# A change to a kernel

A Trainium2 kernel in Tile for eight cores. Each change is traced through the code before it is run; then its result is given, and at the end why.

## The inputs

From the reference program:

~~~python
D_MODEL = 1024
BATCH = 1
SEQ = 512
DEPTH = 2
CTX_LEN = 256
GRID_W = 64
N_EVEN = (DEPTH + 1) // 2
N_ODD = DEPTH // 2
EPS = 1e-6
RET_HEADS = 4
RET_HEAD_DIM = D_MODEL // 8
RET_W = RET_HEADS * RET_HEAD_DIM
RET_CHUNK = 128
ROPE_BASE = 10000.0
ROPE_PAIRS = (RET_HEAD_DIM // 8, 3 * RET_HEAD_DIM // 16, 3 * RET_HEAD_DIM // 16)
CONV_CH = D_MODEL // 2
CONV_K = 31
EVEN_IN = 4 * RET_W + 2 * CONV_CH
EVEN_MIX = RET_W + CONV_CH
POOL_CH = D_MODEL // 2
POOL_WINDOWS = (2, 4, 8, 16)
POOL_GROUPS = len(POOL_WINDOWS)
POOL_GC = POOL_CH // POOL_GROUPS
SG_CH = D_MODEL // 2
SG_GROUPS = 4
SG_GC = SG_CH // SG_GROUPS
SG_CHUNK = 128
ODD_IN = POOL_CH + 2 * SG_CH
ODD_MIX = POOL_CH + SG_CH
D_FF = ((8 * D_MODEL // 3 + 255) // 256) * 256
kernel_name = 'hybrid_retention_conformer_pool_gmlp_prefix_dit'
_first_inputs = setup_float32
_narrow_inputs = setup_float32
~~~

The reference program's inputs, by name, type and shape, before any split over the cores:

~~~text
x: bfloat16 [1, 512, 1024]
c: bfloat16 [1, 1024]
ctx: bfloat16 [1, 256, 1024]
c_ctx: bfloat16 [1024]
ada_w: bfloat16 [2, 1024, 6144]
ada_b: bfloat16 [2, 6144]
norm_w: bfloat16 [2, 2, 1024]
even_w_in: bfloat16 [1, 1024, 3072]
even_w_out: bfloat16 [1, 1024, 1024]
ret_decay_logit: bfloat16 [1, 2, 4]
conv_dw_w: bfloat16 [1, 31, 512]
conv_ln_w: bfloat16 [1, 512]
conv_ln_b: bfloat16 [1, 512]
odd_w_in: bfloat16 [1, 1024, 1536]
odd_w_out: bfloat16 [1, 1024, 1024]
pool_w: bfloat16 [1, 4, 128, 128]
pool_scale: bfloat16 [1, 512]
sg_ln_w: bfloat16 [1, 512]
sg_ln_b: bfloat16 [1, 512]
sg_w: bfloat16 [1, 4, 128, 128]
sg_b: bfloat16 [1, 4, 128]
ffn_w_gate: bfloat16 [2, 1024, 2816]
ffn_w_up: bfloat16 [2, 1024, 2816]
ffn_w_down: bfloat16 [2, 2816, 1024]
final_norm_w: bfloat16 [1024]
~~~

## The kernel

This version passes the check below. Parts that the changes do not touch are left out, as marked.

~~~python
import numpy as np
import ml_dtypes
import concourse.bass as bass
from concourse import mybir
BF = mybir.dt.bfloat16
F32 = mybir.dt.float32
AF = mybir.ActivationFunctionType
OP = mybir.AluOpType
G = [list(range(8))]
ALL = ("core_a", "core_b", "hbm")
EPS = 1e-6
POOL_WINDOWS = (2, 4, 8, 16)
def input_shard_spec():
    return {
        "ffn_w_gate": (None, None, ALL),
        "ffn_w_up": (None, None, ALL),
        "ffn_w_down": (None, ALL, None),
    }
def _rope_tables():
    l, lc = 512, 256
    pairs = (16, 24, 24)
    t = np.arange(l)
    xs = (np.full(l, float(lc)), (t // 64).astype(np.float64), (t % 64).astype(np.float64))
    cs = (np.arange(lc).astype(np.float64), np.zeros(lc), np.zeros(lc))
    def ang(ps):
        out = []
        for p, n in zip(ps, pairs):
            freq = 10000.0 ** (-np.arange(n) / n)
            out.append(p[:, None] * freq[None, :])
        return np.concatenate(out, axis=1)
# ... lines 31 to 35 left out
def _pool_tables():
    L = 512
    A = np.zeros((4, L, L))
# ... lines 39 to 48 left out
        g, sh = r // 2, r % 2
# ... lines 50 to 54 left out
def kernel(tc, ins, outs):
    nc = tc.nc
    V, A, GP, PE, SP = nc.vector, nc.scalar, nc.gpsimd, nc.tensor, nc.sync
# ... lines 58 to 72 left out
    ET = mybir.EngineType
# ... lines 74 to 79 left out
    ):
        cur = [P]
        def T(shape, dt, name):
            return cur[0].tile(shape, dt, name=name)
        def TP(shape, dt, name):
            return P.tile(shape, dt, name=name)
        pctr = [0]
        def PS(shape, dt=F32, b=None):
            if b is None:
                b = pctr[0] % 7
                pctr[0] += 1
            return PSP.tile(shape, dt, name="ps", tag=f"ps{b}")
        def bank(b=None):
            return PS([128, 512], b=b)
        def dep(i, on):
            tc.add_manual_dep(i.ins, on.ins.name, mybir.DependencyInfo(mybir.DependencyClass.Sync, mybir.DependencyReason.DATA), reason="dma order")
        bulk = []
        depth = [3]
        gate_on = [None]
        def bload(t, src):
            i = SP.dma_start(out=t, in_=src)
            if len(bulk) >= depth[0]:
                dep(i, bulk[-depth[0]])
            if gate_on[0] is not None:
                dep(i, gate_on[0])
                gate_on[0] = None
            bulk.append(i)
            return i
        def act(out, in_, func, **kw):
            return A.activation(out=out, in_=in_, func=func, **kw)
        def tt(out, a, b, op):
            return V.tensor_tensor(out=out, in0=a, in1=b, op=op)
        def ts(out, a, s1, op0, s2=None, op1=None):
            if op1 is None:
                return V.tensor_scalar(out=out, in0=a, scalar1=s1, scalar2=None, op0=op0)
            return V.tensor_scalar(out=out, in0=a, scalar1=s1, scalar2=s2, op0=op0, op1=op1)
        def stt(out, a, s1, b, op0, op1, **kw):
            return V.scalar_tensor_tensor(out=out, in0=a, scalar=s1, in1=b, op0=op0, op1=op1, **kw)
        LNEXP = "natural_log_exp_and_others"
# ... lines 119 to 128 left out
        ident = idp[:, 0, :]
# ... lines 130 to 140 left out
        ones = TP([128, 128], BF, "ones")
# ... lines 142 to 146 left out
        wbank = WPS.tile([128, 512], F32, name="wbank")
        def warm(n):
            for _ in range(n):
                PE.matmul(wbank[:], lhsT=ones[:], rhs=junk[:], start=True, stop=True)
        pid = nc.partition_id()
        hd = pid // 2
        sh = pid % 2
        ph = pid // 4
# ... lines 155 to 196 left out
        sgw = TP([128, 128], BF, "sgw")
        sgbr = TP([1, 128], BF, "sgbr")
        sglnb = TP([1, 128], BF, "sglnb")
        pown = TP([128, 2, 256], BF, "pown")
        phalo = TP([64, 256], BF, "phalo")
        plw = TP([128, 128], BF, "plw")
        def loads_tiny():
            SP.dma_start(out=sgbr[:], in_=ins["sg_b"][0][bass.ds(hd, 1), :])
            SP.dma_start(out=sglnb[:], in_=ins["sg_ln_b"][:, bass.ds(hd * 128, 128)])
            SP.dma_start(out=phalo[:], in_=halo_d[bass.ds(pid, 1)].rearrange("o p t -> (o p) t"))
            SP.dma_start(out=plw[:], in_=ins["pool_w"][0][bass.ds(hd, 1)].rearrange("o c d -> (o c) d"))
            bload(pown[:], own_d[bass.ds(pid, 1)].rearrange("o p b t -> (o p) b t"))
# ... lines 209 to 224 left out
        def loads_1b(a, b):
            for k in range(a, b, 2):
                bload(ada1[:, k:k + 2], adak[1][:, k:k + 2, bass.ds(pid * 768, 768)])
        def load_sgw():
            SP.dma_start(out=sgw[:], in_=ins["sg_w"][0][bass.ds(hd, 1)].rearrange("o q p -> (o q) p"))
        def load_ffn(i):
            wg_ = P.tile([128, 8, 352], BF, name=f"fwg{i}", tag="fwg")
            wu_ = P.tile([128, 8, 352], BF, name=f"fwu{i}", tag="fwu")
            wd_ = P.tile([128, 3, 1024], BF, name=f"fwd{i}", tag="fwd")
            for hf in range(2):
                for w_, nm in ((wg_, "ffn_w_gate"), (wu_, "ffn_w_up")):
                    bload(w_[:, 4 * hf:4 * hf + 4], ins[nm][i].rearrange("(k p) n -> p k n", p=128)[:, 4 * hf:4 * hf + 4])
            return wg_, wu_, wd_
        def load_down(i, wd_):
            bload(wd_[:, 0:2, :], ins["ffn_w_down"][i][0:256, :].rearrange("(k p) n -> p k n", p=128))
            bload(wd_[0:96, 2, :], ins["ffn_w_down"][i][256:352, :])
        def sigm(t, w):
            act(t, t, AF.Exp, scale=-1.0)
            act(t, t, AF.Ln, bias=w)
            act(t, t, AF.Exp, scale=-1.0)
# ... lines 245 to 249 left out
        V.tensor_copy(out=cs[:], in_=cps[:])
# ... lines 251 to 254 left out
        V.reciprocal(out=ce[:], in_=ce[:])
# ... lines 256 to 265 left out
        def sq_act(i):
            act(sqj[:], xt[:, i, :], AF.Square, accum_out=ssq[:, i:i + 1])
        def sq_dve(i):
            stt(sqv[:], xt[:, i, :], 1.0, xt[:, i, :], OP.mult, OP.mult, accum_out=ssq[:, i:i + 1])
        def rst_of(i):
            act(rst[:, i:i + 2], ssq[:, i:i + 2], AF.Ln, scale=1.0 / 1024, bias=epst[:])
            act(rst[:, i:i + 2], rst[:, i:i + 2], AF.Exp, scale=-0.5)
        def xnorm(i):
            ts(xn[:, i, :], xt[:, i, :], rst[:, i:i + 1], OP.mult)
# ... lines 275 to 284 left out
        V.tensor_copy(out=lgt[:], in_=lgb16[:])
# ... lines 286 to 298 left out
        V.tensor_copy(out=vA[:], in_=vAp[:])
# ... lines 300 to 309 left out
        ffn0 = load_ffn(0)
        with tc.collective(replica_groups=G, shared_outs=[modA[:]], sems=1) as cc:
            inc = cc.remote_dma_broadcast_einops(modA[:], modAs[:], remote_sem=cc.sems[0], repeat="R p j v -> S p R j v")
            cc.wait_inc(cc.sems[0], inc, acquire=[modA[:]])
        tpb = [PS([128, 2, 512], BF, b=3 + j) for j in range(4)]
        def xT(k, i):
            PE.transpose(tpb[k // 2][:, k % 2, 128 * i:128 * i + 128], xn[:, i, 128 * k:128 * k + 128], ident)
# ... lines 317 to 344 left out
        V.tensor_copy(out=cwT[:], in_=cwps[:])
# ... lines 346 to 359 left out
        def hqv(k):
            return hq[:, k, :, bass.ds(sh, 1), :].rearrange("p S o i -> p S (o i)")
        def v32(t):
            return t.rearrange("p (S i) -> p S i", i=32)
# ... lines 364 to 385 left out
        V.tensor_copy(out=U2[64:128, 14:526], in_=U2[0:64, 15:527])
# ... lines 387 to 408 left out
        def qtv(a):
            return ktv[:, a, :, bass.ds(sh, 1), :].rearrange("p S o i -> p S (o i)")
# ... lines 411 to 422 left out
        with tc.collective(replica_groups=G, shared_outs=[crecv[:]], sems=1) as cc:
            inc = cc.remote_dma_broadcast_einops(crecv[:], csend[:].rearrange("p (S t) -> p S t", t=32), remote_sem=cc.sems[0], rearrange="R p S t -> S p R t")
            cc.wait_inc(cc.sems[0], inc, acquire=[crecv[:]])
        for k in range(8):
            if k % 2 == 0:
# ... lines 428 to 430 left out
        def dview(j):
            src, s0 = (Ds, 384 - 128 * j) if j < 4 else (Dc, 128 - 128 * (j - 4))
            return src[:, s0:s0 + 512].rearrange("p (s u) -> p s u", u=64)[:, :, 0:32]
        vsb = T([128, 6, 128], BF, "vsb")
        ssb = T([128, 6, 256], BF, "ssb")
        def vmm(hf):
            vp_ = PS([128, 3, 128], b=5 if hf == 0 else 0)
            for i in range(3):
                for k in range(8):
                    c0 = (3 * hf + i) * 128
                    PE.matmul(vp_[:, i, :], lhsT=hT[:, k, c0:c0 + 128], rhs=wv[:, k, :], start=(k == 0), stop=(k == 7))
            return vp_
        def score(jj, b):
            sp_ = PS([128, 2, 256], b=b)
            for u in range(2):
                j = 2 * jj + u
                PE.matmul(sp_[:, u, :], lhsT=kro[:, 128 * j:128 * j + 128], rhs=qro[:], start=True, stop=True)
            return sp_
        def smul(jj, sp_):
            for u in range(2):
                j = 2 * jj + u
                tt(v32(ssb[:, j, :]), v32(sp_[:, u, :]), dview(j), OP.mult)
# ... lines 453 to 471 left out
        FB = [(0, 128), (128, 128), (256, 96)]
        def ffn_bias(l, wts, Bv):
            wg_, wu_, wd_ = wts
            bb = T([128, 8], BF, f"bb{l}")
            bs = TP([128, 6], F32, f"bs{l}")
            def prep():
                V.tensor_copy(out=bb[:], in_=Bv)
            def run():
                bps = PS([128, 6], b=2)
                for f, (f0, fn) in enumerate(FB):
                    for u, w in enumerate((wg_, wu_)):
                        for k in range(8):
                            PE.matmul(bps[0:fn, 2 * f + u:2 * f + u + 1], lhsT=w[:, k, f0:f0 + fn], rhs=bb[:, k:k + 1], start=(k == 0), stop=(k == 7))
                def fin():
                    V.tensor_copy(out=bs[:, 0:4], in_=bps[:, 0:4])
                    V.tensor_copy(out=bs[0:96, 4:6], in_=bps[0:96, 4:6])
                return fin
            return bs, prep, run
# ... lines 490 to 500 left out
        act(crs[:], cst2[:], AF.Ln, scale=1.0 / 512, bias=epst[:])
        act(crs[:], crs[:], AF.Exp, scale=-0.5)
        vBp = PS([128, 28], BF, b=5)
        PE.transpose(vBp[:], vecB[:], ident[0:28, 0:28])
        vB = TP([128, 28], F32, "vB")
        def mods_mm(name, w, nb, p_, ks, open_=False):
            for k in ks:
                for j in range(nb):
                    PE.matmul(p_[:, j:j + 1], lhsT=w[:, k, 128 * j:128 * j + 128], rhs=scT[:, k, 0:1], start=(k == 0 and j == 0), stop=(k == 7 and j == nb - 1), skip_group_check=True)
        def mods_add(name, p_, nb, vrow):
            s_ = T([128, nb], F32, name + "s")
            tt(s_[:], p_[:], vB[:, vrow:vrow + nb], OP.add)
            return s_
        def mods_ag(name, s_, nb):
            d_ = TP([128, 8, nb], F32, name)
            with tc.collective(replica_groups=G, shared_outs=[d_[:]], sems=1) as cc:
                inc = cc.remote_dma_broadcast_einops(d_[:], s_[:], remote_sem=cc.sems[0], repeat="R p j -> S p R j")
                cc.wait_inc(cc.sems[0], inc, acquire=[d_[:]])
            return d_[:].rearrange("p r j -> p (r j)")
        smul(2, s2_)
# ... lines 521 to 523 left out
        for j in range(6):
            PE.matmul(yps[:], lhsT=vsb[:, j, :], rhs=ssb[:, j, :], start=(j == 0), stop=(j == 5))
        V.tensor_copy(out=vB[:], in_=vBp[:])
        cpk = T([128, 4, 64], F32, "cpk")
        tt(gsl[:], gps, gz[:], OP.mult)
        for b in range(2):
            for sp in range(2):
                (V if b == 0 else GP).tensor_tensor(out=cpk[64 * b:64 * b + 64].rearrange("p c (t s) -> p c t s", s=2)[:, :, :, sp], in0=cce[64 * sp:64 * sp + 64].rearrange("p (c b) t -> p c b t", b=2)[:, :, b, :], in1=crs[64 * sp:64 * sp + 64].unsqueeze(1).to_broadcast([64, 4, 32]), op=OP.mult)
        sB = mods_add("modB", pB, 4, 2)
        mB = mods_ag("modB", sB, 4)
        csc = T([128, 4, 64], F32, "csc")
        csg = T([128, 4, 64], F32, "csg")
        ysq = T([128, 256], BF, "ysq")
        act(ysq[:], yps[:], AF.Square)
        for c in (2, 3):
            act(csc[:, c, :], cpk[:, c, :], AF.Identity, scale=vB[:, 12 + c:13 + c], bias=vB[:, 16 + c:17 + c])
        for c in (0, 1):
            ts(csc[:, c, :], cpk[:, c, :], vB[:, 12 + c:13 + c], OP.mult, vB[:, 16 + c:17 + c], OP.add)
        y2 = PS([128, 256], b=1)
        PE.matmul(y2[:], lhsT=ones[:], rhs=ysq[:], start=True, stop=True)
        yg = T([128, 256], F32, "yg")
        tt(yg[:], yps[:], gsl[:], OP.mult)
        ts(csg[:], csc[:], -40.0, OP.max)
        yr = T([128, 256], F32, "yr")
        act(yr[:], y2[:], AF.Ln, scale=1.0 / 128, bias=epst[:])
        act(csg[:], csg[:], AF.Exp, scale=-1.0)
        act(yr[:], yr[:], AF.Exp, scale=-0.5)
        rsend = T([128, 8, 32], BF, "rsend")
        ri = tt(rsend[:].rearrange("p S i -> p (S i)"), yg[:], yr[:], OP.mult)
        gate_on[0] = ri
        loads_1b(0, 6)
        def proj_first(w, rhs, ks, bks):
            ops_ = [PS([128, 4, 64], b=b) for b in bks]
            for n, k in enumerate(ks):
                for d in range(8):
                    PE.matmul(ops_[d // 4][:, d % 4, :], lhsT=w[:, k, 128 * d:128 * d + 128], rhs=rhs[:, k, :], start=(n == 0 and d % 4 == 0), stop=False, skip_group_check=True)
            return ops_
        mixT = T([128, 8, 64], BF, "mixT")
        rrecv = T([128, 8, 32], BF, "rrecv")
        with tc.collective(replica_groups=G, shared_outs=[rrecv[:]], sems=1) as cc:
            inc = cc.remote_dma_broadcast_einops(rrecv[:], rsend[:], remote_sem=cc.sems[0], rearrange="R p S t -> S p R t")
            cc.wait_inc(cc.sems[0], inc, acquire=[rrecv[:]])
        rrv = rrecv[:].rearrange("p (h s) i -> p h (s i)", s=2)
        act(csg[:], csg[:], AF.Ln, bias=onet[:])
        act(csg[:], csg[:], AF.Exp, scale=-1.0)
        tt(mixT[:, 4:8, :], csc[:], csg[:], OP.mult)
        xops = PS([128, 8, 64], BF, b=3)
        for k in range(8):
            PE.transpose(xops[:, k, :], xo[:, 128 * k:128 * k + 128], ident[0:64, 0:64])
        bs0, prep0, run0 = ffn_bias(0, ffn0, mB[:, 8:16])
        prep0()
        warm(2)
        x0 = TP([128, 8, 64], F32, "x0")
        act(x0[:], xops[:], AF.Copy)
        ops0 = proj_first(ewo, mixT, (4, 5, 6, 7), (0, 1))
        V.tensor_copy(out=mixT[:, 0:4, :], in_=rrv)
        def scale_vec(name, sc, nw):
            a = T([128, 8], F32, name)
            ts(a[:], sc, 1.0, OP.add)
            tt(a[:], a[:], nw, OP.mult)
            return a
        def bc(v, n, w=64):
            return v.unsqueeze(2).to_broadcast([128, n, w])
        def norm_begin(name, b):
            return PS([128, 65], b=b), P.tile([128, 8, 64], BF, name=name + "sq", tag="nsq")
        def norm_mm(st):
            for k in range(8):
                PE.matmul(st[0][:, 0:64], lhsT=ones[:], rhs=st[1][:, k, :], start=(k == 0), stop=(k == 7))
        def proj_second(name, ops_, w, rhs, ks, gate, xin, Av, b):
            x1 = TP([128, 8, 64], F32, name)
            xA = P.tile([128, 8, 64], BF, name=name + "A", tag="xA")
            st = norm_begin(name, b)
            for hh in range(2):
                for d in range(4 * hh, 4 * hh + 4):
                    for n, k in enumerate(ks):
                        PE.matmul(ops_[hh][:, d % 4, :], lhsT=w[:, k, 128 * d:128 * d + 128], rhs=rhs[:, k, :], start=False, stop=(n == 3 and d % 4 == 3), skip_group_check=True)
            for hh in range(2):
                a, b = 4 * hh, 4 * hh + 4
                for d in range(a, b):
                    stt(x1[:, d, :], ops_[hh][:, d % 4, :], gate[:, d:d + 1], xin[:, d, :], OP.mult, OP.add)
                tt(xA[:, a:b, :], x1[:, a:b, :], bc(Av[:, a:b], 4), OP.mult)
                act(st[1][:, a:b, :], x1[:, a:b, :], AF.Square)
            return x1, xA, st
        def ffn(l, hall, rall, bs, gate, wts, early, mid, inner, iouts):
            wg_, wu_, wd_ = wts
            rv = rall[:].rearrange("p r t -> p (r t)")
            if early is not None:
                early()
            warm(2)
            banks = [[bank(2 * f + u) for u in range(2)] for f in range(3)]
            for q in range(2):
                if q == 1 and mid is not None:
                    mid()
                for f, (f0, fn) in enumerate(FB):
                    for u, w in enumerate((wg_, wu_)):
                        for k in range(4 * q, 4 * q + 4):
                            PE.matmul(banks[f][u][0:fn, :], lhsT=w[:, k, f0:f0 + fn], rhs=hall[:, k].rearrange("p r t -> p (r t)"), start=(k == 0), stop=(k == 7))
            hid = cur[0].tile([128, 3, 512], BF, name=f"hid{l}", tag="hid")
            sl = cur[0].tile([128, 3, 512], BF, name=f"sl{l}", tag="sl")
            g1 = cur[0].tile([128, 3, 512], F32, name=f"g1{l}", tag="g1")
            u1 = cur[0].tile([128, 3, 512], F32, name=f"u1{l}", tag="u1")
            for f, (f0, fn) in enumerate(FB):
                tt(g1[0:fn, f, :], banks[f][0][0:fn, :], rv[0:fn], OP.mult)
                act(sl[0:fn, f, :], g1[0:fn, f, :], AF.Silu, bias=bs[0:fn, 2 * f:2 * f + 1])
                tt(u1[0:fn, f, :], banks[f][1][0:fn, :], rv[0:fn], OP.mult)
                stt(hid[0:fn, f, :], u1[0:fn, f, :], bs[0:fn, 2 * f + 1:2 * f + 2], sl[0:fn, f, :], OP.add, OP.mult)
            A.preload_act_table_set(LNEXP)
            rss = cur[0].tile([128, 8, 512], BF, name=f"rss{l}", tag="rss")
            PIECES = [(0, 2), (2, 4), (4, 6), (6, 7), (7, 8)]
            rsr = [cur[0].tile([128, 8, b - a, 64], BF, name=f"rsr{l}_{a}", tag=f"rsr{a}") for a, b in PIECES]
            dn = {}
            def d01(ds_):
                for d in ds_:
                    dn[d] = bank(d if d < 6 else d - 6)
                    for f in range(2):
                        PE.matmul(dn[d][:], lhsT=wd_[:, f, 128 * d:128 * d + 128], rhs=hid[:, f, :], start=(f == 0), stop=False)
            d01(range(0, 4))
            with tc.collective(replica_groups=G, shared_outs=[r[:] for r in rsr] + iouts, sems=11) as cc:
                for pc, (a, b) in enumerate(PIECES):
                    if pc > 1:
                        d01(range(a, b))
                    for d in range(a, b):
                        PE.matmul(dn[d][:], lhsT=wd_[0:96, 2, 128 * d:128 * d + 128], rhs=hid[0:96, 2, :], start=False, stop=True)
                    if b - a == 2:
                        act(rss[:, a, :], dn[a][:], AF.Copy, scale=gate[:, a:a + 1])
                        li = ts(rss[:, a + 1, :], dn[a + 1][:], gate[:, a + 1:a + 2], OP.mult)
                    elif a % 2 == 0:
                        act(rss[:, a, :], dn[a][:], AF.Copy, scale=gate[:, a:a + 1])
                    else:
                        li = ts(rss[:, a, :], dn[a][:], gate[:, a:a + 1], OP.mult)
                    inc = cc.remote_dma_broadcast_einops(rsr[pc][:], rss[:, a:b].rearrange("p d (S t) -> p d S t", t=64), remote_sem=cc.sems[pc], rearrange="R p d S t -> S p R d t")
                    cc.wait_inc(cc.sems[pc], inc, acquire=[rsr[pc][:]])
                inner(cc, PIECES, rsr, li)
        A01 = scale_vec("A01", mB[:, 16:24], vA[:, 8:16])
        x1, xA, st = proj_second("x1", ops0, ewo, mixT, (0, 1, 2, 3), mB[:, 0:8], x0, A01, 6)
        hall0 = TP([128, 8, 8, 64], BF, "hall")
        rall0 = TP([128, 8, 64], F32, "rall")
        rs0 = TP([128, 64], F32, "rs")
        def entry(xA, st, hall, rall, rs):
            warm(4)
            norm_mm(st)
            act(rs[:], st[0][:, 0:64], AF.Ln, scale=1.0 / 1024, bias=epst[:])
            ri_ = act(rs[:], rs[:], AF.Exp, scale=-0.5)
            A.preload_act_table_set("silu_and_others")
            with tc.collective(replica_groups=G, shared_outs=[hall[:], rall[:]], sems=3) as cc:
                for q in range(2):
                    inc = cc.remote_dma_broadcast_einops(hall[:, 4 * q:4 * q + 4], xA[:, 4 * q:4 * q + 4, :], remote_sem=cc.sems[q], repeat="R p k t -> S p k R t")
                    cc.wait_inc(cc.sems[q], inc, acquire=[hall[:, 4 * q:4 * q + 4]])
                inc = cc.remote_dma_broadcast_einops(rall[:], rs[:], remote_sem=cc.sems[2], repeat="R p t -> S p R t")
                cc.wait_inc(cc.sems[2], inc, acquire=[rall[:]])
            return ri_
        ri_ = entry(xA, st, hall0, rall0, rs0)
        fin0 = run0()
        pC = PS([128, 6], b=6)
        mods_mm("modC", ada1, 6, pC, range(0, 6), open_=True)
        fin0()
        epool.__exit__(None, None, None)
        lpool = tc.sbuf_pool(name="late", bufs=1, reuse_waits="tile")
        cur[0] = lpool.__enter__()
        owi = T([128, 8, 3, 128], BF, "owi")
        owo = T([128, 8, 1024], BF, "owo")
        owik = ins["odd_w_in"][0].rearrange("(k p) n -> p k n", p=128)
        owok = ins["odd_w_out"][0].rearrange("(k p) n -> p k n", p=128)
        def loads_2():
            for j, jj in enumerate((0, 2, 1)):
                bload(owi[:, :, j, :], owik[:, :, bass.ds(hd * 128 + 512 * jj, 128)])
        def loads_3():
            for k in (0, 2, 4, 6):
                bload(owo[:, k:k + 2, :], owok[:, k:k + 2, :])
        bbm = T([128, 8], BF, "bbm")
        bbw = T([128, 8, 128], BF, "bbw")
        A10 = T([128, 8], F32, "A10")
        A11 = T([128, 8], F32, "A11")
        x1A = T([128, 8, 64], F32, "x1A")
        mC = TP([128, 8, 6], F32, "modC")[:].rearrange("p r j -> p (r j)")
        wT = TP([128, 128], BF, "wT")
        mixs = TP([128, 2, 8, 64], BF, "mixs")
        GP.memset(mixs[:], 0.0)
        def mid0():
            mods_mm("modC", ada1, 6, pC, range(6, 8))
            sC = mods_add("modC", pC, 6, 6)
            mCt = mC.rearrange("p (r j) -> p r j", j=6)
            with tc.collective(replica_groups=G, shared_outs=[mCt], sems=1) as cc:
                inc = cc.remote_dma_broadcast_einops(mCt, sC[:], remote_sem=cc.sems[0], repeat="R p j -> S p R j")
                cc.wait_inc(cc.sems[0], inc, acquire=[mCt])
            GP.tensor_copy(out=bbm[:], in_=mC[:, 0:8])
            GP.tensor_copy(out=bbw[:], in_=mC[:, 0:8].unsqueeze(2).to_broadcast([128, 8, 128]))
            for a_, i_, v_ in ((A10, 8, 16), (A11, 32, 24)):
                GP.tensor_scalar(out=a_[:], in0=mC[:, i_:i_ + 8], scalar1=1.0, scalar2=None, op0=OP.add)
                GP.tensor_tensor(out=a_[:], in0=a_[:], in1=vA[:, v_:v_ + 8], op=OP.mult)
            GP.tensor_tensor(out=x1A[:], in0=x1[:], in1=bc(A10, 8), op=OP.mult)
        gate_on[0] = ri_
        depth[0] = 3
        loads_1b(6, 8)
        load_down(0, ffn0[2])
        load_sgw()
        loads_2()
        loads_tiny()
        loads_3()
        x2 = TP([128, 8, 64], F32, "x2")
        h1 = P.tile([128, 8, 64], BF, name="h1", tag="xA")
        nsq2 = T([128, 8, 2, 64], BF, "nsq2")
        rsx = T([128, 65], F32, "rsx")
        rsl = T([128, 65], F32, "rsl")
        rsall = T([128, 8, 65], F32, "rsall")
        bib = T([128, 257], F32, "bib")
        rws = T([1, 128], BF, "rws")
        tm = {}
        def inner0(cc, PCS, rsr, li):
            pre = PS([128, 512], b=6)
            for k in range(8):
                PE.matmul(pre[:, 0:256], lhsT=bbw[:, k, :], rhs=owi[:, k, 0:2, :], start=(k == 0), stop=(k == 7))
            for k in range(8):
                PE.matmul(pre[:, 256:257], lhsT=owi[:, k, 2, :], rhs=bbm[:, k:k + 1], start=(k == 0), stop=(k == 7))
            wtp = PS([128, 128], BF, b=2)
            PE.transpose(wtp[:], sgw[:], ident)
            act(bib[:], pre[:, 0:257], AF.Copy)
            act(wT[:], wtp[:], AF.Copy)
            st = PS([128, 65], b=6)
            sem = 5
            for pc, (a, b) in enumerate(PCS):
                sb_ = PS([128, b - a, 64], b=(3, 4, 5, 2, 3)[pc])
                for r in range(8):
                    PE.matmul(sb_[:], lhsT=ident, rhs=rsr[pc][:, r], start=(r == 0), stop=(r == 7))
                for d in range(a, b):
                    stt(h1[:, d, :], sb_[:, d - a, :], A10[:, d:d + 1], x1A[:, d, :], OP.mult, OP.add)
                inc = cc.remote_dma_broadcast_einops(hall0[:, a:b], h1[:, a:b, :], remote_sem=cc.sems[sem], repeat="R p k t -> S p k R t")
                cc.wait_inc(cc.sems[sem], inc, acquire=[hall0[:, a:b]])
                sem += 1
                tt(x2[:, a:b, :], sb_[:], x1[:, a:b, :], OP.add)
                act(nsq2[:, a:b], x2[:, a:b, :].unsqueeze(2).to_broadcast([128, b - a, 2, 64]), AF.Square)
            rwp = PS([1, 128], b=3)
            PE.matmul(rwp[:], lhsT=ones[:, 0:1], rhs=wT[:], start=True, stop=True)
            tm["t"] = PS([128, 256], b=0), PS([128, 256], b=1)
            tm["u"] = PS([128, 256], b=4)
            tm["h"] = PS([64, 128], b=5)
            tok = hall0[:].rearrange("p k r t -> p k (r t)")
            def inp(pc):
                a, b = PCS[pc]
                for k in range(a, b):
                    f, l_ = (k == 0), (k == 7)
                    for blk in range(2):
                        PE.matmul(tm["t"][blk][:], lhsT=tok[:, k, bass.ds(sh * 256 + 128 * blk, 128)], rhs=owi[:, k, 0:2, :], start=f, stop=l_)
                    PE.matmul(tm["u"][:], lhsT=owi[:, k, 2, :], rhs=tok[:, k, bass.ds(sh * 256, 256)], start=f, stop=l_)
                    PE.matmul(tm["h"][:], lhsT=tok[:, k, bass.ds(256 - sh * 64, 64)], rhs=owi[:, k, 0, :], start=f, stop=l_)
            inp(0)
            inp(1)
            nf = nsq2[:].rearrange("p k e t -> p k (e t)")
            for k in range(8):
                PE.matmul(st[:, 0:64], lhsT=ones[:], rhs=nf[:, k, 0:64], start=(k == 0), stop=(k == 7))
            for k in range(8):
                PE.matmul(st[:, 64:65], lhsT=nf[:, k, :], rhs=ones[:, 0:1], start=(k == 0), stop=(k == 7))
            act(rws[:], rwp[:], AF.Copy)
            act(rsl[:], st[:], AF.Ln, scale=1.0 / 1024, bias=epst[:])
            ri1 = act(rsx[:], rsl[:], AF.Exp, scale=-0.5)
            A.preload_act_table_set("gelu_and_others")
            inc = cc.remote_dma_broadcast_einops(rsall[:], rsx[:], remote_sem=cc.sems[sem], repeat="R p f -> S p R f")
            cc.wait_inc(cc.sems[sem], inc, acquire=[rsall[:]])
            for pc in (2, 3, 4):
                inp(pc)
            gate_on[0] = ri1
        ffn(0, hall0, rall0, bs0, mB[:, 24:32], ffn0, None, mid0, inner0, [hall0[:], rsall[:]])
        ffn1 = load_ffn(1)
        tps = PS([128, 128], b=2)
        PE.matmul(tps[:], lhsT=sglnb[:], rhs=rws[:], start=True, stop=False)
        PE.matmul(tps[:], lhsT=ones[0:1, :], rhs=sgbr[:], start=False, stop=True)
        rsT = T([128, 2], F32, "rsT")
        rsv = rsall[:, :, 64].rearrange("p (h b e) -> p h b e", b=2, e=2)
        for e in range(2):
            V.tensor_copy(out=rsT[64 * e:64 * e + 64, :], in_=rsv[64 * e:64 * e + 64, bass.ds(sh, 1), :, e].rearrange("p o b -> p (o b)"))
        rsh = T([64, 1], F32, "rsh")
        V.tensor_copy(out=rsh[:], in_=rsall[0:64, bass.ds(4 - sh, 1), 64])
        vt = T([128, 2, 128], F32, "vt")
        vg = T([128, 2, 128], BF, "vg")
        pcs = T([128, 2, 128], BF, "pcs")
        pch = T([64, 128], BF, "pch")
        for b in range(2):
            stt(vt[:, b, :], tm["t"][b][:, 128:256], rsT[:, b:b + 1], bib[:, 128:256], OP.mult, OP.add)
        act(vg[:], vt[:], AF.Gelu)
        for b in range(2):
            stt(pcs[:, b, :], tm["t"][b][:, 0:128], rsT[:, b:b + 1], bib[:, 0:128], OP.mult, OP.add)
        bst = T([128, 2, 6], F32, "bst")
        for b in range(2):
            V.bn_stats(out=bst[:, b, :], in_=vg[:, b, :])
        stt(pch[:], tm["h"][:], rsh[:], bib[0:64, 0:128], OP.mult, OP.add)
        us = T([128, 256], F32, "us")
        tt(us[:].rearrange("p (r t) -> p r t", t=64), tm["u"][:].rearrange("p (r t) -> p r t", t=64), rsall[:, bass.ds(sh * 4, 4), 0:64], OP.mult)
        uT = T([128, 2, 128], F32, "uT")
        act(uT[:].rearrange("p b t -> p (b t)"), us[:], AF.Gelu, bias=bib[:, 256:257])
        A.preload_act_table_set(LNEXP)
        uw = T([128, 2, 128], F32, "uw")
        utt = T([128, 2, 128], F32, "utt")
        vst = T([128, 8, 2, 6], F32, "vst")
        rmix = T([128, 2, 8, 64], BF, "rmix")
        mix1 = T([128, 8, 64], BF, "mix1")
        with tc.collective(replica_groups=G, shared_outs=[vst[:], rmix[:]], sems=3) as cc:
            inc = cc.remote_dma_broadcast_einops(vst[:], bst[:], remote_sem=cc.sems[0], repeat="R p b c -> S p R b c")
            cc.wait_inc(cc.sems[0], inc, acquire=[vst[:]])
            mp = PS([128, 256], b=3)
            PE.matmul(mp[:], lhsT=pcs[:, 0, :], rhs=pown[:, 0, :], start=True, stop=False)
            PE.matmul(mp[:], lhsT=pcs[:, 1, :], rhs=pown[:, 1, :], start=False, stop=False)
            PE.matmul(mp[:], lhsT=pch[:], rhs=phalo[:], start=False, stop=True)
            ms = T([128, 256], BF, "ms")
            act(ms[:], mp[:], AF.Copy)
            pp2 = PS([128, 256], b=5)
            PE.matmul(pp2[:], lhsT=plw[:], rhs=ms[:], start=True, stop=True)
            act(mixs[:, 0, bass.ds(sh * 4, 4), :], pp2[:].rearrange("p (r t) -> p r t", t=64), AF.Copy, scale=vB[:, 0:1])
            inc = cc.remote_dma_broadcast_einops(rmix[:, 0], mixs[:, 0], remote_sem=cc.sems[1], rearrange="R p S t -> S p R t")
            cc.wait_inc(cc.sems[1], inc, acquire=[rmix[:, 0]])
            tt(utt[:], uT[:], tps[:].unsqueeze(1).to_broadcast([128, 2, 128]), OP.mult)
            ts(uw[:], uT[:], vB[:, 1:2], OP.mult)
            bag = T([128, 2, 2], F32, "bag")
            vsv = vst[:].rearrange("p (g s) b c -> p s g b c", s=2)
            for b in range(2):
                V.bn_aggr(out=bag[:, b, :], in_=vsv[:, bass.ds(sh, 1), :, b, :].rearrange("p o g c -> p (o g) c"))
            vrs = T([128, 2], F32, "vrs")
            act(vrs[:], bag[:, :, 1], AF.Ln, bias=epst[:])
            act(vrs[:], vrs[:], AF.Exp, scale=-0.5)
            vc = T([128, 2, 128], BF, "vc")
            for b in range(2):
                ts(vc[:, b, :], vg[:, b, :], bag[:, b, 0:1], OP.subtract, vrs[:, b:b + 1], OP.mult)
            gp_ = PS([128, 2, 128], b=4)
            for b in range(2):
                PE.matmul(gp_[:, b, :], lhsT=vc[:, b, :], rhs=wT[:], start=True, stop=True)
            tt(uw[:], gp_[:], uw[:], OP.mult)
            tt(mixs[:, 1, bass.ds(sh * 4, 4), :], uw[:].rearrange("p b (e t) -> p (b e) t", t=64), utt[:].rearrange("p b (e t) -> p (b e) t", t=64), OP.add)
            inc = cc.remote_dma_broadcast_einops(rmix[:, 1], mixs[:, 1], remote_sem=cc.sems[2], rearrange="R p S t -> S p R t")
            cc.wait_inc(cc.sems[2], inc, acquire=[rmix[:, 1]])
        rmv = rmix[:].rearrange("p j (g s) t -> p j g s t", s=2)
        bs1, prep1, run1 = ffn_bias(1, ffn1, mC[:, 24:32])
        prep1()
        V.tensor_copy(out=mix1[:, 0:4, :], in_=rmv[:, 0, :, bass.ds(ph, 1), :].rearrange("p g o t -> p g (o t)"))
        fin1 = run1()
        ops1 = proj_first(owo, mix1, (0, 1, 2, 3), (0, 1))
        V.tensor_copy(out=mix1[:, 4:8, :], in_=rmv[:, 1, :, bass.ds(ph, 1), :].rearrange("p g o t -> p g (o t)"))
        fin1()
        x3, xA, st = proj_second("x3", ops1, owo, mix1, (4, 5, 6, 7), mC[:, 16:24], x2, A11, 6)
        fwv = T([128, 8], F32, "fwv")
        def early1():
            V.tensor_copy(out=fwv[:], in_=vB[:, 20:28])
        gate_on[0] = entry(xA, st, hall0, rall0, rs0)
        load_down(1, ffn1[2])
        x4 = T([128, 8, 64], F32, "x4")
        yw = T([128, 8, 64], BF, "yw")
        sq4 = T([128, 8, 64], BF, "sq4")
        ys = T([64, 2, 512], BF, "ys")
        yall = T([64, 2, 8, 512], BF, "yall")
        def inner1(cc, PCS, rsr, li):
            rst4 = PS([64, 1], b=6)
            ytp = [PS([64, 512], BF, b=b) for b in (4, 5)]
            def ysum(pc):
                a, b = PCS[pc]
                sb_ = PS([128, b - a, 64], b=(2, 3)[pc % 2])
                for r in range(8):
                    PE.matmul(sb_[:], lhsT=ident, rhs=rsr[pc][:, r], start=(r == 0), stop=(r == 7))
                tt(x4[:, a:b, :], sb_[:], x3[:, a:b, :], OP.add)
                act(sq4[:, a:b, :], x4[:, a:b, :], AF.Square)
                tt(yw[:, a:b, :], x4[:, a:b, :], bc(fwv[:, a:b], b - a), OP.mult)
            def ytr(pc):
                a, b = PCS[pc]
                for d in range(a, b):
                    PE.matmul(rst4[:], lhsT=sq4[:, d, :], rhs=ones[:, 0:1], start=(d == 0), stop=(d == 7))
                for d in range(a, b):
                    PE.transpose(ytp[d // 4][:, 128 * (d % 4):128 * (d % 4) + 128], yw[:, d, :], ident)
            ysum(0)
            ysum(1)
# ... lines 890 to 896 left out
            ytr(4)
            fr = T([64, 1], F32, "fr")
            act(fr[:], rst4[:], AF.Ln, scale=1.0 / 1024, bias=epst[0:64, :])
            act(fr[:], fr[:], AF.Exp, scale=-0.5)
            act(ys[:, 0, :], ytp[0][:], AF.Copy, scale=fr[:])
            ts(ys[:, 1, :], ytp[1][:], fr[:], OP.mult)
            for q in range(2):
                inc = cc.remote_dma_broadcast_einops(yall[:, q], ys[:, q, :], remote_sem=cc.sems[5 + q], repeat="R p f -> S p R f")
                cc.wait_inc(cc.sems[5 + q], inc, acquire=[yall[:, q]])
        ffn(1, hall0, rall0, bs1, mC[:, 40:48], ffn1, early1, None, inner1, [yall[:]])
        for q in range(2):
            SP.dma_start(out=out[0].rearrange("(r p) d -> p r d", p=64)[:, :, 512 * q:512 * q + 512], in_=yall[:, q])
        lpool.__exit__(None, None, None)
~~~

## The check

Each version is built for the chip and then run in the instruction-level simulator with its race detector on. The run must end, and the outputs must be finite and agree with the reference within bounds. A version can fail by a data race, a semaphore race, a deadlock, NaN or inf, wrong values, a read of memory that it has not written, or a refusal by the build. The simulator fills memory that was never written with NaN and refuses most reads of bytes that still belong to an earlier tile. Tile gives a tile its slot at its first write; tiles of one tag take their slots in the order in which the code first writes them, while other ready work may be reordered; a deadlock over slots is found when the kernel is built.

## Change 1, to the kernel above

~~~diff
--- before.py
+++ after.py
@@ -604,7 +604,7 @@
                 tt(xA[:, a:b, :], x1[:, a:b, :], bc(Av[:, a:b], 4), OP.mult)
                 act(st[1][:, a:b, :], x1[:, a:b, :], AF.Square)
             return x1, xA, st
-        def ffn(l, hall, rall, bs, gate, wts, early, mid, inner, iouts):
+        def ffn(l, hall, rall, bs, gate, wts, early, mid, inner, iouts, nsem):
             wg_, wu_, wd_ = wts
             rv = rall[:].rearrange("p r t -> p (r t)")
             if early is not None:
@@ -638,7 +638,7 @@
                     for f in range(2):
                         PE.matmul(dn[d][:], lhsT=wd_[:, f, 128 * d:128 * d + 128], rhs=hid[:, f, :], start=(f == 0), stop=False)
             d01(range(0, 4))
-            with tc.collective(replica_groups=G, shared_outs=[r[:] for r in rsr] + iouts, sems=11) as cc:
+            with tc.collective(replica_groups=G, shared_outs=[r[:] for r in rsr] + iouts, sems=5 + nsem) as cc:
                 for pc, (a, b) in enumerate(PIECES):
                     if pc > 1:
                         d01(range(a, b))
@@ -729,22 +729,35 @@
         bib = T([128, 257], F32, "bib")
         rws = T([1, 128], BF, "rws")
         tm = {}
+        uw = T([128, 2, 128], F32, "uw")
+        utt = T([128, 2, 128], F32, "utt")
+        vst = T([128, 8, 2, 6], F32, "vst")
+        rmix = T([128, 2, 8, 64], BF, "rmix")
+        mix1 = T([128, 8, 64], BF, "mix1")
+        rsT = T([128, 2], F32, "rsT")
+        rsh = T([64, 1], F32, "rsh")
+        vt = T([128, 2, 128], F32, "vt")
+        vg = T([128, 2, 128], BF, "vg")
+        pcs = T([128, 2, 128], BF, "pcs")
+        pch = T([64, 128], BF, "pch")
+        bst = T([128, 2, 6], F32, "bst")
+        us = T([128, 256], F32, "us")
+        uT = T([128, 2, 128], F32, "uT")
+        ms = T([128, 256], BF, "ms")
+        bag = T([128, 2, 2], F32, "bag")
+        vrs = T([128, 2], F32, "vrs")
+        vc = T([128, 2, 128], BF, "vc")
+        fout = {}
         def inner0(cc, PCS, rsr, li):
-            pre = PS([128, 512], b=6)
-            for k in range(8):
-                PE.matmul(pre[:, 0:256], lhsT=bbw[:, k, :], rhs=owi[:, k, 0:2, :], start=(k == 0), stop=(k == 7))
-            for k in range(8):
-                PE.matmul(pre[:, 256:257], lhsT=owi[:, k, 2, :], rhs=bbm[:, k:k + 1], start=(k == 0), stop=(k == 7))
-            wtp = PS([128, 128], BF, b=2)
-            PE.transpose(wtp[:], sgw[:], ident)
-            act(bib[:], pre[:, 0:257], AF.Copy)
-            act(wT[:], wtp[:], AF.Copy)
             st = PS([128, 65], b=6)
             sem = 5
+            wtp = PS([128, 128], BF, b=2)
             for pc, (a, b) in enumerate(PCS):
-                sb_ = PS([128, b - a, 64], b=(3, 4, 5, 2, 3)[pc])
+                sb_ = PS([128, b - a, 64], b=(3, 4, 5, 6, 3)[pc]) if pc != 3 else PS([128, b - a, 64], b=4)
                 for r in range(8):
                     PE.matmul(sb_[:], lhsT=ident, rhs=rsr[pc][:, r], start=(r == 0), stop=(r == 7))
+                if pc == 1:
+                    PE.transpose(wtp[:], sgw[:], ident)
                 for d in range(a, b):
                     stt(h1[:, d, :], sb_[:, d - a, :], A10[:, d:d + 1], x1A[:, d, :], OP.mult, OP.add)
                 inc = cc.remote_dma_broadcast_einops(hall0[:, a:b], h1[:, a:b, :], remote_sem=cc.sems[sem], repeat="R p k t -> S p k R t")
@@ -752,11 +765,17 @@
                 sem += 1
                 tt(x2[:, a:b, :], sb_[:], x1[:, a:b, :], OP.add)
                 act(nsq2[:, a:b], x2[:, a:b, :].unsqueeze(2).to_broadcast([128, b - a, 2, 64]), AF.Square)
-            rwp = PS([1, 128], b=3)
-            PE.matmul(rwp[:], lhsT=ones[:, 0:1], rhs=wT[:], start=True, stop=True)
+                if pc == 0:
+                    act(wT[:], wtp[:], AF.Copy)
+            pre = PS([128, 512], b=5)
+            for k in range(8):
+                PE.matmul(pre[:, 0:256], lhsT=bbw[:, k, :], rhs=owi[:, k, 0:2, :], start=(k == 0), stop=(k == 7))
+            for k in range(8):
+                PE.matmul(pre[:, 256:257], lhsT=owi[:, k, 2, :], rhs=bbm[:, k:k + 1], start=(k == 0), stop=(k == 7))
+            PE.matmul(pre[0:1, 384:512], lhsT=ones[:, 0:1], rhs=wT[:], start=True, stop=True)
             tm["t"] = PS([128, 256], b=0), PS([128, 256], b=1)
             tm["u"] = PS([128, 256], b=4)
-            tm["h"] = PS([64, 128], b=5)
+            tm["h"] = PS([64, 128], b=3)
             tok = hall0[:].rearrange("p k r t -> p k (r t)")
             def inp(pc):
                 a, b = PCS[pc]
@@ -766,103 +785,90 @@
                         PE.matmul(tm["t"][blk][:], lhsT=tok[:, k, bass.ds(sh * 256 + 128 * blk, 128)], rhs=owi[:, k, 0:2, :], start=f, stop=l_)
                     PE.matmul(tm["u"][:], lhsT=owi[:, k, 2, :], rhs=tok[:, k, bass.ds(sh * 256, 256)], start=f, stop=l_)
                     PE.matmul(tm["h"][:], lhsT=tok[:, k, bass.ds(256 - sh * 64, 64)], rhs=owi[:, k, 0, :], start=f, stop=l_)
-            inp(0)
-            inp(1)
             nf = nsq2[:].rearrange("p k e t -> p k (e t)")
             for k in range(8):
                 PE.matmul(st[:, 0:64], lhsT=ones[:], rhs=nf[:, k, 0:64], start=(k == 0), stop=(k == 7))
             for k in range(8):
                 PE.matmul(st[:, 64:65], lhsT=nf[:, k, :], rhs=ones[:, 0:1], start=(k == 0), stop=(k == 7))
-            act(rws[:], rwp[:], AF.Copy)
             act(rsl[:], st[:], AF.Ln, scale=1.0 / 1024, bias=epst[:])
-            ri1 = act(rsx[:], rsl[:], AF.Exp, scale=-0.5)
+            act(rsx[:], rsl[:], AF.Exp, scale=-0.5)
             A.preload_act_table_set("gelu_and_others")
+            act(bib[:], pre[:, 0:257], AF.Copy)
+            act(rws[:], pre[0:1, 384:512], AF.Copy)
             inc = cc.remote_dma_broadcast_einops(rsall[:], rsx[:], remote_sem=cc.sems[sem], repeat="R p f -> S p R f")
             cc.wait_inc(cc.sems[sem], inc, acquire=[rsall[:]])
-            for pc in (2, 3, 4):
+            sem += 1
+            for pc in range(5):
                 inp(pc)
-            gate_on[0] = ri1
-        ffn(0, hall0, rall0, bs0, mB[:, 24:32], ffn0, None, mid0, inner0, [hall0[:], rsall[:]])
-        ffn1 = load_ffn(1)
-        tps = PS([128, 128], b=2)
-        PE.matmul(tps[:], lhsT=sglnb[:], rhs=rws[:], start=True, stop=False)
-        PE.matmul(tps[:], lhsT=ones[0:1, :], rhs=sgbr[:], start=False, stop=True)
-        rsT = T([128, 2], F32, "rsT")
-        rsv = rsall[:, :, 64].rearrange("p (h b e) -> p h b e", b=2, e=2)
-        for e in range(2):
-            V.tensor_copy(out=rsT[64 * e:64 * e + 64, :], in_=rsv[64 * e:64 * e + 64, bass.ds(sh, 1), :, e].rearrange("p o b -> p (o b)"))
-        rsh = T([64, 1], F32, "rsh")
-        V.tensor_copy(out=rsh[:], in_=rsall[0:64, bass.ds(4 - sh, 1), 64])
-        vt = T([128, 2, 128], F32, "vt")
-        vg = T([128, 2, 128], BF, "vg")
-        pcs = T([128, 2, 128], BF, "pcs")
-        pch = T([64, 128], BF, "pch")
-        for b in range(2):
-            stt(vt[:, b, :], tm["t"][b][:, 128:256], rsT[:, b:b + 1], bib[:, 128:256], OP.mult, OP.add)
-        act(vg[:], vt[:], AF.Gelu)
-        for b in range(2):
-            stt(pcs[:, b, :], tm["t"][b][:, 0:128], rsT[:, b:b + 1], bib[:, 0:128], OP.mult, OP.add)
-        bst = T([128, 2, 6], F32, "bst")
-        for b in range(2):
-            V.bn_stats(out=bst[:, b, :], in_=vg[:, b, :])
-        stt(pch[:], tm["h"][:], rsh[:], bib[0:64, 0:128], OP.mult, OP.add)
-        us = T([128, 256], F32, "us")
-        tt(us[:].rearrange("p (r t) -> p r t", t=64), tm["u"][:].rearrange("p (r t) -> p r t", t=64), rsall[:, bass.ds(sh * 4, 4), 0:64], OP.mult)
-        uT = T([128, 2, 128], F32, "uT")
-        act(uT[:].rearrange("p b t -> p (b t)"), us[:], AF.Gelu, bias=bib[:, 256:257])
-        A.preload_act_table_set(LNEXP)
-        uw = T([128, 2, 128], F32, "uw")
-        utt = T([128, 2, 128], F32, "utt")
-        vst = T([128, 8, 2, 6], F32, "vst")
-        rmix = T([128, 2, 8, 64], BF, "rmix")
-        mix1 = T([128, 8, 64], BF, "mix1")
-        with tc.collective(replica_groups=G, shared_outs=[vst[:], rmix[:]], sems=3) as cc:
-            inc = cc.remote_dma_broadcast_einops(vst[:], bst[:], remote_sem=cc.sems[0], repeat="R p b c -> S p R b c")
-            cc.wait_inc(cc.sems[0], inc, acquire=[vst[:]])
-            mp = PS([128, 256], b=3)
+            tps = PS([128, 128], b=2)
+            PE.matmul(tps[:], lhsT=sglnb[:], rhs=rws[:], start=True, stop=False)
+            PE.matmul(tps[:], lhsT=ones[0:1, :], rhs=sgbr[:], start=False, stop=True)
+            rsv = rsall[:, :, 64].rearrange("p (h b e) -> p h b e", b=2, e=2)
+            for e in range(2):
+                V.tensor_copy(out=rsT[64 * e:64 * e + 64, :], in_=rsv[64 * e:64 * e + 64, bass.ds(sh, 1), :, e].rearrange("p o b -> p (o b)"))
+            for b in range(2):
+                stt(vt[:, b, :], tm["t"][b][:, 128:256], rsT[:, b:b + 1], bib[:, 128:256], OP.mult, OP.add)
+            act(vg[:], vt[:], AF.Gelu)
+            tt(us[:].rearrange("p (r t) -> p r t", t=64), tm["u"][:].rearrange("p (r t) -> p r t", t=64), rsall[:, bass.ds(sh * 4, 4), 0:64], OP.mult)
+            act(uT[:].rearrange("p b t -> p (b t)"), us[:], AF.Gelu, bias=bib[:, 256:257])
+            for b in range(2):
+                bi_ = V.bn_stats(out=bst[:, b, :], in_=vg[:, b, :])
+            inc = cc.remote_dma_broadcast_einops(vst[:], bst[:], remote_sem=cc.sems[sem], repeat="R p b c -> S p R b c")
+            cc.wait_inc(cc.sems[sem], inc, acquire=[vst[:]])
+            sem += 1
+            gate_on[0] = bi_
+            fout["f"] = load_ffn(1)
+            for b in range(2):
+                stt(pcs[:, b, :], tm["t"][b][:, 0:128], rsT[:, b:b + 1], bib[:, 0:128], OP.mult, OP.add)
+            V.tensor_copy(out=rsh[:], in_=rsall[0:64, bass.ds(4 - sh, 1), 64])
+            stt(pch[:], tm["h"][:], rsh[:], bib[0:64, 0:128], OP.mult, OP.add)
+            warm(3)
+            mp = PS([128, 256], b=5)
             PE.matmul(mp[:], lhsT=pcs[:, 0, :], rhs=pown[:, 0, :], start=True, stop=False)
             PE.matmul(mp[:], lhsT=pcs[:, 1, :], rhs=pown[:, 1, :], start=False, stop=False)
             PE.matmul(mp[:], lhsT=pch[:], rhs=phalo[:], start=False, stop=True)
-            ms = T([128, 256], BF, "ms")
             act(ms[:], mp[:], AF.Copy)
-            pp2 = PS([128, 256], b=5)
-            PE.matmul(pp2[:], lhsT=plw[:], rhs=ms[:], start=True, stop=True)
-            act(mixs[:, 0, bass.ds(sh * 4, 4), :], pp2[:].rearrange("p (r t) -> p r t", t=64), AF.Copy, scale=vB[:, 0:1])
-            inc = cc.remote_dma_broadcast_einops(rmix[:, 0], mixs[:, 0], remote_sem=cc.sems[1], rearrange="R p S t -> S p R t")
-            cc.wait_inc(cc.sems[1], inc, acquire=[rmix[:, 0]])
+            A.preload_act_table_set(LNEXP)
             tt(utt[:], uT[:], tps[:].unsqueeze(1).to_broadcast([128, 2, 128]), OP.mult)
             ts(uw[:], uT[:], vB[:, 1:2], OP.mult)
-            bag = T([128, 2, 2], F32, "bag")
+            pp2 = PS([128, 256], b=3)
+            PE.matmul(pp2[:], lhsT=plw[:], rhs=ms[:], start=True, stop=True)
+            ts(mixs[:, 0, bass.ds(sh * 4, 4), :], pp2[:].rearrange("p (r t) -> p r t", t=64), vB[:, 0:1], OP.mult)
+            inc = cc.remote_dma_broadcast_einops(rmix[:, 0], mixs[:, 0], remote_sem=cc.sems[sem], rearrange="R p S t -> S p R t")
+            cc.wait_inc(cc.sems[sem], inc, acquire=[rmix[:, 0]])
+            sem += 1
             vsv = vst[:].rearrange("p (g s) b c -> p s g b c", s=2)
             for b in range(2):
                 V.bn_aggr(out=bag[:, b, :], in_=vsv[:, bass.ds(sh, 1), :, b, :].rearrange("p o g c -> p (o g) c"))
-            vrs = T([128, 2], F32, "vrs")
             act(vrs[:], bag[:, :, 1], AF.Ln, bias=epst[:])
             act(vrs[:], vrs[:], AF.Exp, scale=-0.5)
-            vc = T([128, 2, 128], BF, "vc")
             for b in range(2):
                 ts(vc[:, b, :], vg[:, b, :], bag[:, b, 0:1], OP.subtract, vrs[:, b:b + 1], OP.mult)
+            warm(4)
             gp_ = PS([128, 2, 128], b=4)
             for b in range(2):
                 PE.matmul(gp_[:, b, :], lhsT=vc[:, b, :], rhs=wT[:], start=True, stop=True)
             tt(uw[:], gp_[:], uw[:], OP.mult)
             tt(mixs[:, 1, bass.ds(sh * 4, 4), :], uw[:].rearrange("p b (e t) -> p (b e) t", t=64), utt[:].rearrange("p b (e t) -> p (b e) t", t=64), OP.add)
-            inc = cc.remote_dma_broadcast_einops(rmix[:, 1], mixs[:, 1], remote_sem=cc.sems[2], rearrange="R p S t -> S p R t")
-            cc.wait_inc(cc.sems[2], inc, acquire=[rmix[:, 1]])
-        rmv = rmix[:].rearrange("p j (g s) t -> p j g s t", s=2)
+            inc = cc.remote_dma_broadcast_einops(rmix[:, 1], mixs[:, 1], remote_sem=cc.sems[sem], rearrange="R p S t -> S p R t")
+            cc.wait_inc(cc.sems[sem], inc, acquire=[rmix[:, 1]])
+            rmv = rmix[:].rearrange("p j (g s) t -> p j g s t", s=2)
+            V.tensor_copy(out=mix1[:, 0:4, :], in_=rmv[:, 0, :, bass.ds(ph, 1), :].rearrange("p g o t -> p g (o t)"))
+            warm(2)
+            fout["o"] = proj_first(owo, mix1, (0, 1, 2, 3), (0, 1))
+            V.tensor_copy(out=mix1[:, 4:8, :], in_=rmv[:, 1, :, bass.ds(ph, 1), :].rearrange("p g o t -> p g (o t)"))
+        ffn(0, hall0, rall0, bs0, mB[:, 24:32], ffn0, None, mid0, inner0, [hall0[:], rsall[:], vst[:], rmix[:]], 9)
+        ffn1 = fout["f"]
+        ops1 = fout["o"]
         bs1, prep1, run1 = ffn_bias(1, ffn1, mC[:, 24:32])
         prep1()
-        V.tensor_copy(out=mix1[:, 0:4, :], in_=rmv[:, 0, :, bass.ds(ph, 1), :].rearrange("p g o t -> p g (o t)"))
-        fin1 = run1()
-        ops1 = proj_first(owo, mix1, (0, 1, 2, 3), (0, 1))
-        V.tensor_copy(out=mix1[:, 4:8, :], in_=rmv[:, 1, :, bass.ds(ph, 1), :].rearrange("p g o t -> p g (o t)"))
-        fin1()
         x3, xA, st = proj_second("x3", ops1, owo, mix1, (4, 5, 6, 7), mC[:, 16:24], x2, A11, 6)
         fwv = T([128, 8], F32, "fwv")
         def early1():
             V.tensor_copy(out=fwv[:], in_=vB[:, 20:28])
         gate_on[0] = entry(xA, st, hall0, rall0, rs0)
         load_down(1, ffn1[2])
+        run1()()
         x4 = T([128, 8, 64], F32, "x4")
         yw = T([128, 8, 64], BF, "yw")
         sq4 = T([128, 8, 64], BF, "sq4")
@@ -903,7 +909,7 @@
             for q in range(2):
                 inc = cc.remote_dma_broadcast_einops(yall[:, q], ys[:, q, :], remote_sem=cc.sems[5 + q], repeat="R p f -> S p R f")
                 cc.wait_inc(cc.sems[5 + q], inc, acquire=[yall[:, q]])
-        ffn(1, hall0, rall0, bs1, mC[:, 40:48], ffn1, early1, None, inner1, [yall[:]])
+        ffn(1, hall0, rall0, bs1, mC[:, 40:48], ffn1, early1, None, inner1, [yall[:]], 2)
         for q in range(2):
             SP.dma_start(out=out[0].rearrange("(r p) d -> p r d", p=64)[:, :, 512 * q:512 * q + 512], in_=yall[:, q])
         lpool.__exit__(None, None, None)
~~~

### Trace

1. Hunks in order.
 - `ffn` gains `nsem`; the collective takes `sems=5 + nsem`.
 - The late-pool tiles `uw` to `vc` are declared before `inner0`, with `fout = {}` added.
 - In `inner0`, the `pre` block leaves the top; `wtp` (tag ps2) is declared alone; `sb_` uses banks 3, 4, 5, 4, 3; `PE.transpose(wtp[:], ...)` sits under `if pc == 1`; the `wT` copy sits under `if pc == 0`.
 - After the loop, `pre` moves to bank 5 and takes the row sum in `pre[0:1, 384:512]`; `rwp` goes; `tm["h"]` moves to bank 3.
 - All five `inp` trips run after the norm sums; `bib` and `rws` are copied later.
 - The former post-`ffn` odd-layer code moves inside the collective and uses `sems[sem]`; `load_ffn(1)` and `proj_first` move inside through `fout`; `pp2` is scaled on the Vector engine; warms are added.
 - `run1()()` moves after `load_down(1, ...)`; the second `ffn` call passes 2.

2. Semaphores. Is any index out of range? For l=0 there are 5+9=14, indices 0 to 13. The pieces take 0 to 4 and the hall broadcasts 5 to 9. `rsall` takes 10, after which `sem += 1` gives 11 for `vst`, 12 for `rmix[:, 0]` and 13 for `rmix[:, 1]`. For l=1 there are 5+2=7, and the printed `sems[5 + q]` reaches 6. Each wait has its own semaphore, so no sharing arises. `[hall0[:], rsall[:], vst[:], rmix[:]]` names every new destination.

3. Banks at entry to `inner0`. `dn[d]` occupies banks 0 to 5, with d=6 in bank 0 and d=7 in bank 1. Bank 2 last held `dn[2]`, read by the piece-1 `act(rss[:, a, :], dn[a][:], ...)`. Bank 6 is taken by `st`. The expression for `sb_` picks 3, 4, 5 for pc 0 to 2, 4 for pc 3 through the `else`, and 3 for pc 4; the listed 6 at index 3 is never used. Each reuse comes after the readers `stt` and `tt` of the earlier tile in code order, so no slot cycle arises among them.

4. Which instruction first writes `wtp`, and which first reads it? The loop body is, in order: the eight matmuls into `sb_`, `if pc == 1: PE.transpose(wtp[:], sgw[:], ident)`, the `stt` pair, the broadcast, `tt`, the `nsq2` activation, then `if pc == 0: act(wT[:], wtp[:], AF.Copy)`.
 - Trip pc=0: a, b = 0, 2. The transpose condition is false. `h1[:, 0:2]`, `x2[:, 0:2]` and `nsq2[:, 0:2]` are written. Then the `wT` copy is traced and reads `wtp`.
 - Trip pc=1: a, b = 2, 4. The transpose writes `wtp`. The copy condition is false.
 - Trip pc=4: neither condition is true.
 So the only read of `wtp` precedes its only write in the traced code.

5. Could another write of those bytes, or reordering, repair this? `wtp` is created by `PS([128, 128], BF, b=2)` just before the loop and nothing else names it. Dependencies follow the traced order: a read traced before a write makes the later write wait for the read, never the reverse. So the transpose cannot legitimately be moved ahead to feed the copy. The removed lines had `PE.transpose(wtp[:], sgw[:], ident)` ahead of `act(wT[:], wtp[:], AF.Copy)`; the new version inverts that pair.

6. What does the copy find? `wtp` has had no first write, so it has no slot of its own at that point. The bytes behind tag ps2 were last `dn[2]`, an fp32 tile of layer 0's down projection. The Trainium skill's page "PSUM — Partial Sum Buffer" says that PSUM data persists until written and that only TensorE changes its written-bits; nothing clears bank 2 between. The read is therefore of bytes that belong to an earlier tile or were never written under this name, which the check refuses. A slot cycle is the alternative shape, if the read must wait for a slot that only the transpose can claim while the transpose waits for the read. The printed lines do not settle which of these is reported; the access itself is certain.

7. If the copy did run, where would the bytes go? `wT` is the stationary operand's partner in `PE.matmul(pre[0:1, 384:512], lhsT=ones[:, 0:1], rhs=wT[:], ...)` and the moving operand in both `gp_` matmuls. No later line rewrites `wT`. The gate branch and `rws` would then carry wrong or NaN data, but that lies after the read.

8. `pre` in bank 5: three groups are written in sequence at columns 0:256, 256:257 and 384:512. Does a later start spoil an earlier one? The same skill page says that the first matmul clears bits and not data over the bank and quadrants, so the finished columns stay. The row ends at 512 fp32, which is one bank. Both readers, `bib` and `rws`, are traced before `mp` reuses bank 5.

9. `inp` groups: `tm["t"]` in banks 0 and 1, `tm["u"]` in 4, `tm["h"]` in 3. Each open group owns a bank, so no start clears another's bits. `pp2` takes bank 3 after `pch` read `tm["h"]`; `gp_` takes bank 4 after `us` read `tm["u"]`; `proj_first` takes banks 0 and 1 after the `vt` and `pcs` reads; `tps` follows `wtp` in bank 2.

10. New operand: `ts(mixs[:, 0, ...], pp2..., vB[:, 0:1], OP.mult)` has one PSUM tensor input, a pointer scalar from SBUF and an SBUF output, which the Vector engine may take. `mixs` is zeroed by `GP.memset` beforehand.

11. Moved load: `gate_on[0] = bi_` precedes `fout["f"] = load_ffn(1)`, and the layer-0 gate and up matmuls are traced earlier, so tags fwg and fwu have finished readers. `load_down(1, ...)` still follows. `bs1` is written by `run1()()` before `ffn(1, ...)` reads it; `bb1` is filled by `prep1()` first. Bank 2 for `bps` comes after `utt` read `tps`. These orders hold.

12. Weighing. Every other place closes. The `wtp` inversion is unconditional on all eight cores and on every schedule, and it comes early in `inner0`. The forecast is a refused read of unwritten or foreign PSUM bytes at `act(wT[:], wtp[:], AF.Copy)`; a slot deadlock or a builder refusal is the next likeliest report, with NaN behind them.

Verdict before the run: it reads memory that it has not written, or goes out of bounds (chance of passing: 3 in 100).

### Result

The version read memory that it had not written, or went out of bounds.

~~~text
concourse.bass_interp.WorkerFailure: Worker process crashed during simulation: 2 (exit code 1), 3 (exit code 1), 4 (exit code 1), 5 (exit code 1), 6 (exit code 1)
Worker 2 raised RuntimeError: Attempt to read data for psum tensor ps_1101 (id: 53) accessed memory that's potentially conflicting with
- ps_1054 (line 91, id: 46)
(The other workers' errors are in this exception's `raised`, and on stderr.)
~~~

## Trying a fix

Steps 4 and 6 found this fault: `ps_1101` (id 53) fits `wtp`, the seventh tile requested after `dn[2]`, which fits `ps_1054` (id 46) in tag ps2. The repair must trace the `wT` copy after the transpose; `if pc == 1` on the copy suffices.

~~~diff
--- before.py
+++ after.py
@@ -766,5 +766,5 @@
                 tt(x2[:, a:b, :], sb_[:], x1[:, a:b, :], OP.add)
                 act(nsq2[:, a:b], x2[:, a:b, :].unsqueeze(2).to_broadcast([128, b - a, 2, 64]), AF.Square)
-                if pc == 0:
+                if pc == 1:
                     act(wT[:], wtp[:], AF.Copy)
             pre = PS([128, 512], b=5)
~~~

In trip 1 the transpose now claims bank 2 after `dn[2]` was read, and the copy depends on it. `wT` is still filled before the row sum and `gp_`, and `tps` takes bank 2 afterwards. No tile, semaphore or space total is added. What remains is a fault that the early stop hid, in the fourteen-semaphore collective or the moved weight loads; the printed orders show none, so a pass is likelier. Chance of passing: 85 in 100.

The patched version passed the check.

The pass confirms that `wtp` must be written before the `wT` copy, and that the other moved parts hold together in the simulator; the patched version was not run on a chip. No run tested those hunks one by one. The patch cures the fault and adds no order beyond the data dependency. The transpose stays in trip 1 and only the copy moves one trip later. The printed code shows no other place to mend.

## Why change 1 failed

The rule stated under "The check" decides the case: a tile gets its slot at its first write, and most reads of bytes that still belong to an earlier tile are refused, the `wT` copy's read here among them. Before the change these lines were protected by their order, with `PE.transpose` ahead of the copy and both before the loop.

A chip would be harmed too (not run): the Trainium skill's page "PSUM — Partial Sum Buffer" says data stays until overwritten, so the copy would take leftover bytes. `wT` then feeds the row sum and both `gp_` matmuls, and no printed line rewrites it.

The trace in hindsight. Step 4 decided it, by running trips 0, 1 and 4. Step 6 left open whether a slot deadlock or a refused read would be reported; the result settles it as a refused read of bytes shared with an earlier tile. Its naming of `dn[2]` as that earlier tile fits the count of tiles in the try. For layer 1, step 2 relied on the printed `sems[5 + q]` while part of `inner1` is left out; the patched version keeps 5+2=7 there and passes in the simulator.

To carry over. When a tile's write and read are moved into a loop under separate trip conditions, run the trips in order and check that the writing trip comes no later than the reading trip, and that the write stands first within a shared trip.
